# A change to a kernel

A Trainium2 kernel in raw Bass. Each change is traced through the code before it is run; then its result is given, and at the end why.

## The inputs

From the reference program:

~~~python
D_MODEL = 1024
BATCH = 1
SEQ = 256
DEPTH = 2
N_A_LAYERS = DEPTH // 2
N_B_LAYERS = DEPTH - N_A_LAYERS
POOL_WINDOWS = (2, 4, 8, 16)
N_POOL_GROUPS = len(POOL_WINDOWS)
POOL_GROUP = D_MODEL // N_POOL_GROUPS
HEAD_DIM = 64
N_HEADS = D_MODEL // HEAD_DIM
MOBA_BLOCK = 256
MOBA_TOPK = 3
Q_BLOCK = 128
NUM_BUCKETS = 32
MAX_DISTANCE = 128
D_FF = -(-8 * D_MODEL // (3 * 256)) * 256
EPS = 1e-6
DEPTH_2 = 1
CTX_LEN = 256
GRID_W = 64
HG_HEADS = 4
HG_DK = 128
HG_DV = 128
HG_KEY_WIDTH = HG_HEADS * HG_DK
HG_WIDTH = HG_HEADS * HG_DV
HG_CHUNK = 16
CM_CHUNK = 128
CM_GROUPS = 4
CM_WIDTH = 512
CM_GROUP_DIM = CM_WIDTH // CM_GROUPS
ROWS_PER_CHUNK = CM_CHUNK // GRID_W
SPLIT_IDX = (HG_KEY_WIDTH, 2 * HG_KEY_WIDTH, 3 * HG_KEY_WIDTH, 3 * HG_KEY_WIDTH + HG_WIDTH,
             3 * HG_KEY_WIDTH + 2 * HG_WIDTH, 3 * HG_KEY_WIDTH + 2 * HG_WIDTH + 2 * CM_WIDTH)
D_IN = 3 * HG_KEY_WIDTH + 2 * HG_WIDTH + 2 * CM_WIDTH + 2 * D_MODEL
N_EXPERTS = 64
TOP_K = 8
def setup_inputs(seed=0):
    out = dict(first_inputs(seed))
    for name, value in second_inputs(seed + 1).items():
        if name != "x":
            out[name + "_2"] = value
    return out
def setup_inputs(seed=0):
    import zlib
    import numpy as np
    out = dict(_drawn_inputs(seed))
    spreads = {}
    factors = {'ctx_2': 4.952,
     'c_ctx_2': 5.013,
     'g_post_ffn_2': 4.032,
     'lb_logits_2': 6.733,
     'g_hgrn_out_2': 2.775,
     'cm_ln_b_2': 5.651}
    for name, (base, spread) in spreads.items():
        noise = np.random.default_rng([zlib.crc32(name.encode()), seed]).standard_normal(out[name].shape)
        drawn = base * np.exp(spread * noise) if base else spread * noise
        out[name] = jnp.asarray(drawn.astype(out[name].dtype))
    for name, factor in factors.items():
        out[name] = (out[name] * factor).astype(out[name].dtype)
    return out
~~~

## The kernel

This version passes the check below. Parts that the changes do not touch are left out, as marked.

~~~python
import math
from contextlib import ExitStack, contextmanager
import numpy as np
import concourse.bass as bass
from concourse import mybir
P = 128
T = 256
NT = T // P
D = 1024
KD = D // P
D_FF = 2816
HID = 256
FFN_UNITS = D_FF // HID
EXPERTS = 64
MOE_UNITS = EXPERTS + 1
GROUPS = 8
HEADS = 16
# ... lines 18 to 21 left out
GLA_HEADS = 4
CHUNK = 16
CM = 512
# ... lines 25 to 37 left out
NFEAT = _at
# ... lines 39 to 51 left out
NCONST = _at
def constants():
# ... lines 54 to 66 left out
    levels = [inner]
# ... lines 68 to 80 left out
    causal = np.repeat((u <= t).astype(np.int32)[:, None, :], GLA_HEADS, axis=1).reshape(P, GLA_HEADS * P)
# ... lines 82 to 88 left out
class Pos:
# ... lines 90 to 94 left out
    def add(self, name, k=1):
        self.n[name] = self.n.get(name, 0) + k
    @contextmanager
    def loop(self, eng, times, per):
# ... lines 99 to 103 left out
        for name, v in self.n.items():
            d = v - start.get(name, 0)
            assert d == per.get(name, 0), (name, d)
            self.n[name] = v + d * (times - 1)
def program(nc, stream, x, ctx, feat, rows, consts, pool_c, causal_c, buckets_c, rel_bias, w_router, w_spatial, out):
    f32, f32r, i32 = mybir.dt.float32, mybir.dt.float32r, mybir.dt.int32
    ALU, ACT = mybir.AluOpType, mybir.ActivationFunctionType
    AXX = mybir.AxisListType.X
    es = ExitStack()
    with es:
        size = 207 * 1024
        es.enter_context(nc.sbuf_tensor("slab", [P, size // 4], f32))
        slab_at = nc.sbuf_base - size
        def place(start, *wanted):
            made = []
            for name, shape, *dt in wanted:
                n = 4 * int(np.prod(shape[1:]))
                assert start + n <= size, (name, start, n)
# ... lines 122 to 132 stand in the diff
            phase, ("a_hi", [P, NT, HID], f32r), ("a_lo", [P, NT, HID], f32r), ("a_tok", [P, NT, HID]),
            ("sg", [P, NT, HID]))
        pool_m, pool_s, oneh, rb, rv, _ = place(
            unit_end, ("pool_m", [P, 4 * T + 4 * P]), ("pool_s", [P, D]), ("oneh", [BUCKETS, 384]),
            ("rb", [BUCKETS, HEADS]), ("rv", [HEADS, 384]))
        q_even, q_odd, kT, v_tok, pt0, pt1, pr_odd, mx, rs, rr, att_end = place(
            phase, ("q_even", [P, KD, T]), ("q_odd", [P, KD, T]), ("kT", [P, KD, T]), ("v_tok", [P, NT, D]),
            ("pt0", [P, 4, T]), ("pt1", [P, 4, P]), ("pr_odd", [P, 12 * P]), ("mx", [P, 2, 8]), ("rs", [P, 2, 8]),
            ("rr", [P, 8]))
        h2_hi, h2_lo, _ = place(att_end, ("h2_hi", [P, KD, T], f32r), ("h2_lo", [P, KD, T], f32r))
        ada_out, end = place(att_end, ("ada_out", [4, 6 * D]))
        bias, _ = place(size - 4 * HEADS * T, ("bias", [P, HEADS, T]))
        assert end <= size - 4 * HEADS * T
        fin_g, _ = place(unit_end, ("fin_g", [P, D]))
        tail = (size - 4 * (2 * 512 + 2 * D + NT * MOE_UNITS) - 64) // 32 * 32
        s0, gt1, gt2, comb, _ = place(
            tail, ("s0", [P, 2, 512]), ("gt1", [P, D]), ("gt2", [P, D]), ("comb", [P, NT, MOE_UNITS]))
        lb, oml, lbend = place(phase, ("lb", [P, 2, 512]), ("oml", [P, 2, 512]))
        zk, zf, zv, zq, ex, ki_at = place(
            lbend, ("zk", [P, 2, NT, 512]), ("zf", [P, 2, NT, 512]), ("zv", [P, 2, NT, 512]),
            ("zq", [P, 2, NT, 512]), ("ex", [P, 4, GLA_HEADS, P]))
# ... lines 154 to 172 stand in the diff
            ("gsc", [P, NT, 8]), ("gm8", [P, NT, 8]), ("gkeep", [P, NT, 8]), ("gkeep2", [P, NT, 8]),
            ("t64", [P, NT, EXPERTS]), ("wsum", [P, NT]))
        ps = es.enter_context(nc.psum_tensor("ps", [P, 8, 512], f32))
        scratch = nc.dram_tensor("bias_scratch", (HEADS, P, 384), f32, kind="Internal").ap()
        def const(name, rows_=P):
            a, b = CONST[name]
            return cst[0:rows_, a:b]
        def vec(name):
            a, b = FEAT[name]
            return ft[:, a:b]
        ident = const("ident")
# ... lines 184 to 190 left out
        def sem(name):
            assert name not in names
            names.add(name)
            return es.enter_context(nc.semaphore(name))
        loaded = [sem(f"loaded{i}") for i in range(RAW // 2)]
        hi_ready, lo_ready, piece_used = sem("hi_ready"), sem("lo_ready"), sem("piece_used")
        g_free = sem("g_free")
        x_ready, rms_ready, xn_ready = sem("x_ready"), sem("rms_ready"), sem("xn_ready")
        t_done, h_hi, h_lo = sem("t_done"), sem("h_hi"), sem("h_lo")
        silu_ready, act_ready, act_t, act_hi = sem("silu_ready"), sem("act_ready"), sem("act_t"), sem("act_hi")
        dve_step, act_step = sem("dve_step"), sem("act_step")
        in_x, in_first, in_second, in_fin, in_gate, in_ctx, in_merge, in_router = (
            sem("in_x"), sem("in_first"), sem("in_second"), sem("in_fin"), sem("in_gate"), sem("in_ctx"), sem("in_merge"), sem("in_router"))
        bias_mm, bias_rows, bias_out, bias_in = sem("bias_mm"), sem("bias_rows"), sem("bias_out"), sem("bias_in")
        q_zero = sem("q_zero")
        s_done, p_raw, p_exp, p_ready, pt_done, pt0_ready, pt1_ready, pv_done, o_hi, o_lo = (
            sem("s_done"), sem("p_raw"), sem("p_exp"), sem("p_ready"), sem("pt_done"), sem("pt0_ready"),
            sem("pt1_ready"), sem("pv_done"), sem("o_hi"), sem("o_lo"))
        lb_diff, lb_ready, pool_step = sem("lb_diff"), sem("lb_ready"), sem("pool_step")
        c_silu, ad_ready, ada_copied, mod_mm, gate_mm, mod_ready, gate_ready = (
            sem("c_silu"), sem("ad_ready"), sem("ada_copied"), sem("mod_mm"), sem("gate_mm"), sem("mod_ready"),
            sem("gate_ready"))
        gates_done = sem("gates_done")
        sig_ready, f_ready, log_ready, k_ready = (
            sem("sig_ready"), sem("f_ready"), sem("log_ready"), sem("k_ready"))
        flip_mm, flip_ready = sem("flip_mm"), sem("flip_ready")
        cx_r, cx_exp, cx_k, cx_s, cx_ready = sem("cx_r"), sem("cx_exp"), sem("cx_k"), sem("cx_s"), sem("cx_ready")
# ... lines 218 to 224 stand in the diff
        zero_ready, ats_zero = sem("zero_ready"), sem("ats_zero")
        r_w, r_mm, r_sig = sem("r_w"), sem("r_mm"), sem("r_sig")
        res_ready, stored = sem("res_ready"), sem("stored")
        XR_POOL, XR_FFN0, XR_WO, XR_FFN1, XR_FIN, XR_MIX = 2, 4, 6, 8, 10, 12
        LOADS = stream.shape[0]
# ... lines 230 to 233 left out
        def kc(d, t):
            return ex[:, 2 * d + t, :, :].rearrange("p h n -> p (h n)")
        block = es.enter_context(nc.Block())
        @block.sync
        def _(sp):
# ... lines 239 to 243 left out
            sp.dma_start(x_tok[:, :, :], x.rearrange("(t p) d -> p t d", p=P)).then_inc(in_x, 16)
            sp.dma_start(cst[:, :], consts).then_inc(in_first, 16)
            sp.dma_start(ft[:, :], feat).then_inc(in_first, 16)
# ... lines 247 to 258 left out
            sp.dma_start(out.rearrange("(t p) d -> p t d", p=P), x_tok[:, :, :]).then_inc(stored, 16)
            sp.wait_ge(stored, 16)
        @block.gpsimd
        def _(pool):
            def row(dst, name):
                a, b = ROWS[name]
                return pool.dma_start(dst, rows[0:1, a:b].partition_broadcast(P))
            nc.gpsimd.memset(eps[:, :], EPS).then_inc(zero_ready, 1)
            nc.gpsimd.memset(zero[:, :].bitcast(f32), 0.0).then_inc(zero_ready, 1)
            pool.wait_ge(in_first, 48)
            row(pool_s[:, :], "pool_scale").then_inc(in_second, 16)
            pool.dma_start(oneh[:, :], buckets_c).then_inc(in_second, 16)
            pool.dma_start(rb[:, :], rel_bias).then_inc(in_second, 16)
            pool.dma_start(causal[:, :, :].rearrange("p h k -> p (h k)"), causal_c).then_inc(in_second, 16)
# ... lines 273 to 275 left out
            shifted = bass.AP(tensor=scratch.tensor, offset=scratch.offset + P - 1,
                              ap=[[384 - 1, P], [P * 384, HEADS], [1, T]])
            pool.dma_start(bias[:, :, :], shifted).then_inc(bias_in, 16)
            pool.wait_ge(x_ready, XR_FFN0)
            nc.gpsimd.memset(q_even[DH:, :, :], 0.0).then_inc(q_zero, 1)
            nc.gpsimd.memset(q_odd[0:DH, :, :], 0.0).then_inc(q_zero, 1)
            pool.wait_ge(x_ready, XR_WO)
            row(fin_g[:, :], "final_norm").then_inc(in_fin, 16)
            pool.dma_start(ctx_tok[:, :, :], ctx.rearrange("(t p) d -> p t d", p=P)).then_inc(in_ctx, 16)
# ... lines 285 to 290 stand in the diff
            for g, dst in enumerate((gt1, gt2)):
                nc.gpsimd.tensor_tensor(dst[:, :], dst[:, :], gate_rows[:, g, :], ALU.add).then_inc(pool_step, 1)
                pool.wait_ge(pool_step, g + 1)
# ... lines 294 to 303 stand in the diff
        @block.tensor
        def _(pe):
            pos = Pos()
            def three(o, l_hi, l_lo, r_hi, r_lo, start, stop, shared=False):
                pe.matmul(o, l_hi, r_hi, start=start, stop=False, skip_group_check=shared)
# ... lines 309 to 313 left out
            def done(last):
                last.then_inc(piece_used, 1)
# ... lines 316 to 323 left out
            def chunk(hi, lo, kts=tuple(range(KD)), banks=None, waits=True):
                if banks is None:
                    free_fill()
                    b = pos.n.get("fill", 0) % 2
                    banks = (2 * b, 2 * b + 1)
                    pos.add("fill")
                for j in range(len(kts) // 2):
                    slot = piece()
                    for jj in range(2):
                        k = kts[2 * j + jj]
                        if waits:
                            wait_h(k)
                        for t in range(NT):
                            c = slice(jj * 512, (jj + 1) * 512)
                            last = three(ps[:, banks[t], :], hi[tok(k, t)], lo[tok(k, t)], w_hi[:, slot, c],
                                         w_lo[:, slot, c], k == kts[0], k == kts[-1])
                    done(last)
# ... lines 341 to 358 left out
            def norm_t(parts=1):
                for j in range(4):
                    for kk in range(2):
                        for t in range(NT):
                            if j % (4 // parts) == 0 and kk == 0:
                                pe.wait_ge(xn_ready, pos("xn", NT * (j * parts // 4) + t + 1))
# ... lines 365 to 426 left out
            pe.wait_ge(xn_ready, 2)
# ... lines 428 to 505 left out
            def modulation(c):
                if c:
                    pe.wait_ge(ada_copied, c)
                for k in range(KD):
                    if k % 2 == 0:
                        slot = piece()
                    cols = slice((k % 2) * 512, (k % 2 + 1) * 512)
# ... lines 513 to 538 left out
            for c in range(2):
                chunk(x_hi, x_lo, banks=(4 + c, 6 + c), waits=False)
# ... lines 541 to 568 left out
            for _ in range(2):
                chunk(x_hi, x_lo)
            pe.wait_ge(g_free, pos("fill"))
            pe.wait_ge(cx_ready, 2)
            for r, (src, at) in enumerate(((xn, 1), (zv, 1), (zq, 2))):
                if at == 2:
                    pe.wait_ge(silu_g, 1)
                for t in range(NT):
                    s_ = xn[:, t, 0:512] if r == 0 else src[:, 0, t, :]
                    last = pe.matmul(ps[:, 2 * r + 1 - t, :], const("flip"), s_, start=True, stop=True)
                last.then_inc(flip_mm, 1)
            pe.wait_ge(flip_ready, 3)
            for g in range(4):
                d, a = g // 2, g % 2
                if g:
                    pe.wait_ge(sc_end, g)
# ... lines 585 to 591 stand in the diff
                                     start=True, stop=True)
                last.then_inc(sc_e, 1)
                for h in range(GLA_HEADS):
                    c = slice(h * P, (h + 1) * P)
# ... lines 596 to 601 stand in the diff
                pe.wait_ge(sc_m, 9 * (g + 1))
                for h in range(GLA_HEADS):
                    c0 = h * P
                    last = pe.matmul(ps[:, 7, c0:c0 + P], ki[:, h, :], ex[:, 0, h, :], start=True, stop=True,
                                     skip_group_check=True)
                    for lev, half in enumerate((CHUNK, 2 * CHUNK, 4 * CHUNK), 1):
                        for s in range(0, P, 2 * half):
                            last = pe.matmul(ps[s:s + half, 7, c0 + s + half:c0 + s + 2 * half],
                                             ex[:, lev, h, s:s + half], ex[:, lev, h, s + half:s + 2 * half],
                                             start=True, stop=True, skip_group_check=True)
                last.then_inc(sc_at, 1)
                if a == 0:
                    pe.wait_ge(sc_kk, d + 1)
                    for h in range(GLA_HEADS):
                        c = slice(h * P, (h + 1) * P)
                        last = pe.matmul(ps[:, 3, c], kh[:, c], zv[:, d, 0, c], start=True, stop=True)
                    last.then_inc(sc_u, 1)
# ... lines 619 to 643 stand in the diff
                for g in range(GLA_HEADS):
# ... lines 645 to 650 stand in the diff
            for t in range(NT):
                for h in range(GLA_HEADS):
                    last = pe.transpose(ps[:, 4 + h // 2, (h % 2) * T + t * P:(h % 2) * T + (t + 1) * P],
                                        u_tok[:, t, h * P:(h + 1) * P], ident)
            last.then_inc(m_bt, 1)
            chunk(x_hi, x_lo)
            pos.add("h", 8)
            pe.wait_ge(m_blo, 1)
            for c in range(2):
                chunk(g_hi, g_lo, (0, 1, 2, 3), (4 + 2 * c, 5 + 2 * c), waits=False)
                if c == 0:
                    pe.wait_ge(g_free, pos("fill"))
                chunk(g_hi, g_lo, (4, 5, 6, 7), (c, 2 + c), waits=False)
            norm_t(2)
            for k in range(KD):
                wait_h(k)
            for c in range(2):
                chunk(x_hi, x_lo, banks=(4 + c, 6 + c), waits=False)
# ... lines 669 to 681 left out
        def _(act):
            pos = Pos()
            def step(ins):
                ins.then_inc(act_step, 1)
                pos.add("step")
                act.wait_ge(act_step, pos("step"))
            def prep(k):
                for _ in range(k):
# ... lines 690 to 697 left out
                    if pos.i is not None or n >= RING:
                        act.wait_ge(piece_used, pos("piece", 1 - RING))
                    nc.scalar.activation(w_hi[:, n % RING, :], raw[:, n % RAW, :], ACT.Copy).then_inc(hi_ready, 1)
                    pos.add("piece")
            def ahead():
                prep(min(pos.n.get("pe", 0) + RING, N_PIECES) - pos.n.get("piece", 0))
            def root(parts, version=None, div=D):
# ... lines 705 to 708 left out
                nc.scalar.activation(rms[:, :], ss[:, :], ACT.Sqrt, scale=1.0 / div, bias=eps[:, :]).then_inc(
                    rms_ready, 1)
            def norm_hi(targets):
                for n, (dst, gain, shift) in enumerate(targets):
                    for j in range(4):
# ... lines 714 to 717 left out
                        for k in (2 * j, 2 * j + 1):
                            src = ps[:, 4 + j, (k % 2) * T:(k % 2 + 1) * T]
                            if gain is None:
                                ins = nc.scalar.activation(dst[:, k, :], src, ACT.Copy)
                            elif shift is None:
                                ins = nc.scalar.activation(dst[:, k, :], src, ACT.Copy, scale=gain[:, k:k + 1])
                            else:
                                ins = nc.scalar.activation(dst[:, k, :], src, ACT.Identity, scale=gain[:, k:k + 1],
                                                           bias=shift[:, k:k + 1])
                            ins.then_inc(h_hi, 1)
                    pos.add("h", 8)
                pos.add("t_done", 4)
            def unit_silu(b):
                act.wait_ge(piece_used, pos("pe"))
                if pos.i is not None or pos.n.get("act", 0) > 0:
                    act.wait_ge(act_ready, pos("act"))
                for t in range(NT):
                    nc.scalar.activation(sg[:, t, :], ps[:, 2 * b + t, 0:HID], ACT.Silu).then_inc(silu_ready, 1)
# ... lines 736 to 763 left out
            def gates(zf, d, z):
                act.wait_ge(g_free, Z0 + z)
                step(nc.scalar.activation(zk[:, d, :, :], zf[:, d, :, :], ACT.Sigmoid, scale=-1.0))
                nc.scalar.activation(zf[:, d, :, :], zf[:, d, :, :], ACT.Sigmoid).then_inc(sig_ready, 1)
            def log(zf, d, n):
                act.wait_ge(f_ready, n)
                nc.scalar.activation(zf[:, d, :, :], zf[:, d, :, :], ACT.Ln).then_inc(log_ready, 1)
# ... lines 771 to 780 left out
            nc.scalar.activation(csil[:, :, :].rearrange("p k c -> p (k c)"), vec("c"), ACT.Silu).then_inc(c_silu, 1)
# ... lines 782 to 785 left out
            def after_chunks(k):
                for _ in range(k):
                    pos.add("pe", 4)
                    ahead()
# ... lines 790 to 825 left out
            nc.scalar.activation(lb[:, :, :], lbr[:, :, 0, :], ACT.Sigmoid).then_inc(lb_ready, 1)
# ... lines 827 to 836 left out
            for d in range(2):
                act.wait_ge(cx_r, d + 1)
                for t in range(NT):
                    nc.scalar.activation(kc(d, t), ps[:, 4 + 2 * d + t, :], ACT.Exp).then_inc(cx_exp, 1)
            after_chunks(3)
            gates(zf, 0, 7)
            nc.scalar.activation(zq[:, 0, :, :], zq[:, 0, :, :], ACT.Silu).then_inc(silu_g, 1)
            log(zf, 0, 3)
            act.wait_ge(flip_ready, 1)
            step(nc.scalar.activation(zk[:, 1, :, :], zf[:, 1, :, :], ACT.Sigmoid, scale=-1.0))
            nc.scalar.activation(zf[:, 1, :, :], zf[:, 1, :, :], ACT.Sigmoid).then_inc(sig_ready, 1)
            log(zf, 1, 4)
            for g in range(4):
                d, a = g // 2, g % 2
                if g:
# ... lines 852 to 895 stand in the diff
            norm_hi([(x_hi, None, None)])
            for _ in range(2):
                pos.add("pe", 4)
                ahead()
            act.wait_ge(piece_used, pos("pe"))
            root([ps[:, 4 + 2 * t:6 + 2 * t, :].rearrange("p a b -> p (a b)") for t in range(NT)])
            root([x_tok[:, t, :] for t in range(NT)], XR_MIX)
            norm_hi([(x_hi, gains[:, 2, :], mod[:, 24:, 0])])
            act.wait_ge(r_mm, 1)
            nc.scalar.activation(sc[:, :, :], ps[:, 0:2, 0:EXPERTS], ACT.Sigmoid).then_inc(r_sig, 1)
            units(32, 0)
            act.wait_ge(piece_used, pos("pe"))
            root([ps[:, 4 + 2 * t:6 + 2 * t, :].rearrange("p a b -> p (a b)") for t in range(NT)])
        @block.vector
        def _(dve):
            pos = Pos()
            def step(ins):
                ins.then_inc(dve_step, 1)
                pos.add("step")
                dve.wait_ge(dve_step, pos("step"))
            def prep(k):
                for _ in range(k):
                    n = pos.n.get("piece", 0)
                    dve.wait_ge(hi_ready, pos("piece", 1))
                    nc.vector.tensor_tensor(w_lo[:, n % RING, :], raw[:, n % RAW, :],
                                            w_hi[:, n % RING, :].bitcast(f32), ALU.subtract).then_inc(lo_ready, 1)
                    pos.add("piece")
            def ahead():
                prep(min(pos.n.get("pe", 0) + RING, N_PIECES) - pos.n.get("piece", 0))
            def inverse():
                dve.wait_ge(rms_ready, pos("rms", 1))
                pos.add("rms")
                step(nc.vector.reciprocal(rstd[:, :], rms[:, :]))
            def norm_x(src):
                inverse()
                for t in range(NT):
                    nc.vector.tensor_scalar(xn[:, t, :], src[:, t, :], rstd[:, t:t + 1], None,
                                            ALU.mult).then_inc(xn_ready, 1)
            def norm_lo(targets):
                for dst_hi, dst, gain, shift in targets:
                    for k in range(KD):
# ... lines 937 to 939 left out
                        if gain is None:
                            ins = nc.vector.tensor_tensor(dst[:, k, :], src, high, ALU.subtract)
                        elif shift is None:
                            ins = nc.vector.scalar_tensor_tensor(dst[:, k, :], src, gain[:, k:k + 1], high, ALU.mult,
                                                                 ALU.subtract)
                        else:
# ... lines 946 to 950 left out
                            ins = nc.vector.tensor_tensor(dst[:, k, :], tmp, high, ALU.subtract)
                        ins.then_inc(h_lo, 1)
# ... lines 953 to 955 left out
            def add_residual():
                dve.wait_ge(piece_used, pos("pe"))
                for t in range(NT):
                    nc.vector.tensor_tensor(x_tok[:, t, :], x_tok[:, t, :], wide(t), ALU.add).then_inc(x_ready, 1)
            def unit_act(b, weight):
                for t in range(NT):
                    dve.wait_ge(silu_ready, pos("act", t + 1))
                    up = ps[:, 2 * b + t, HID:2 * HID]
                    if weight is None:
                        ins = nc.vector.tensor_tensor(a_tok[:, t, :], sg[:, t, :], up, ALU.mult)
                    else:
                        ins = nc.vector.scalar_tensor_tensor(a_tok[:, t, :], sg[:, t, :], comb[:, t, weight], up,
                                                             ALU.mult, ALU.mult)
                    ins.then_inc(act_ready, 1)
# ... lines 970 to 997 left out
            def copy_queries(c):
                b = pos.n["fill"] % 2
                pos.add("fill")
                dve.wait_ge(piece_used, pos("pe"))
                k = slice(4 * c, 4 * c + 4)
                for r, dst in ((slice(0, DH), q_even), (slice(DH, P), q_odd)):
                    ins = nc.vector.tensor_copy(dst[r, k, :], ps[r, 2 * b:2 * b + 2, :].rearrange(
                        "p a (k t) -> p (a k) t", k=2))
                    if r.start:
                        ins.then_inc(g_free, 1)
                    else:
                        step(ins)
            def copy_fill(dst, transposed=False):
                b = pos.n["fill"] % 2
                pos.add("fill")
                dve.wait_ge(piece_used, pos("pe"))
# ... lines 1014 to 1016 left out
                nc.vector.tensor_copy(dst, src).then_inc(g_free, 1)
# ... lines 1018 to 1025 left out
            dve.wait_ge(piece_used, pos("pe"))
            for t in range(NT):
                step(nc.vector.tensor_tensor(xn[:, t, :], ps[:, 2 * t:2 * t + 2, :].rearrange("p a b -> p (a b)"),
                                             pool_s[:, :], ALU.mult))
                nc.vector.tensor_tensor(x_tok[:, t, :], x_tok[:, t, :], xn[:, t, :], ALU.add).then_inc(x_ready, 1)
# ... lines 1031 to 1054 left out
            def raw_scores(b):
# ... lines 1056 to 1060 left out
                for n, (pr, src, rel) in enumerate((
# ... lines 1062 to 1065 left out
                    nc.vector.reduce_max(mx[:, b % 2, 4 * n:4 * n + 4], pr, AXX, negate=True).then_inc(p_raw, 1)
            def copy_modulation(c):
                pos.add("pe", 4)
                ahead()
                dve.wait_ge(piece_used, pos("pe"))
                nc.vector.tensor_copy(ada_out[:, c * 512:(c + 1) * 512], ps[0:4, 7, :]).then_inc(ada_copied, 1)
            raw_scores(0)
            for b in range(4):
# ... lines 1074 to 1078 left out
                nc.vector.tensor_tensor(p1, p1, rr[:, 4:8].unsqueeze(2).to_broadcast([P, 4, T]),
                                        ALU.mult).then_inc(p_ready, 1)
# ... lines 1081 to 1089 left out
                nc.vector.tensor_tensor(x_lo[:, 2 * b:2 * b + 2, :],
                                        ps[:, 6, :].rearrange("p (k t) -> p k t", k=2),
                                        x_hi[:, 2 * b:2 * b + 2, :].bitcast(f32), ALU.subtract).then_inc(o_lo, 1)
# ... lines 1093 to 1101 left out
            for n, (g, m, c) in enumerate((("g_pre_mix", 8, 0), ("g_pre_mix", 8, 1), ("g_pre_ffn", 32, 0))):
                ins = nc.vector.scalar_tensor_tensor(gains[:, n, :], mod[:, m:m + 8, c], 1.0, vec(g), ALU.add, ALU.mult)
                if n < 2:
                    step(ins)
                else:
                    ins.then_inc(mod_ready, 1)
# ... lines 1108 to 1124 left out
            for t in range(NT):
                nc.vector.scalar_tensor_tensor(x_tok[:, t, :], x_tok[:, t, :], rstd[:, t:t + 1], fin_g[:, :],
                                               ALU.mult, ALU.mult).then_inc(x_ready, 1)
            def take(dst):
                pos.add("pe", 4)
                ahead()
                b = pos.n["fill"] % 2
                pos.add("fill")
                dve.wait_ge(piece_used, pos("pe"))
                nc.vector.tensor_copy(dst, ps[:, 2 * b:2 * b + 2, :]).then_inc(g_free, 1)
# ... lines 1135 to 1159 left out
            for d in range(2):
                for t in range(NT):
                    dve.wait_ge(cx_exp, 2 * d + t + 1)
                    nc.vector.tensor_tensor(kc(d, t), kc(d, t), zk[:, d, t, :], ALU.mult).then_inc(cx_k, 1)
# ... lines 1164 to 1170 left out
            for r, dst in enumerate((zf, zv, zq)):
                dve.wait_ge(flip_mm, r + 1)
                nc.vector.tensor_copy(dst[:, 1, :, :], ps[:, 2 * r:2 * r + 2, :]).then_inc(flip_ready, 1)
            forget(zf, 1, 4)
            dve.wait_ge(ats_zero, 1)
            for g in range(4):
                d, a = g // 2, g % 2
                dve.wait_ge(sc_t, g + 1)
                dve.wait_ge(sc_x, 9 * (g + 1))
                if a == 0:
                    step(nc.vector.tensor_copy(dt[:, :, :], qp[:, :, P - 1:P]))
                qt = ps[:, 0, :].rearrange("p (h t) -> p h t", h=4)
                kt = ps[:, 1, :].rearrange("p (h t) -> p h t", h=4)
                for dst, src in ((ex[:, 0, :, :], qt), (ki[:, :, :], kt), (qp[:, :, :], qt)):
                    nc.vector.tensor_tensor(dst, dst, src, ALU.mult).then_inc(sc_m, 1)
                for lev, half in enumerate((CHUNK, 2 * CHUNK, 4 * CHUNK), 1):
                    for side, src in ((1, qt), (0, kt)):
# ... lines 1188 to 1193 stand in the diff
                if a == 0:
                    dve.wait_ge(sc_kh, d + 1)
                    nc.vector.tensor_tensor(kh[:, :], kh[:, :], zk[:, d, 0, :], ALU.mult).then_inc(sc_kk, 1)
                    dve.wait_ge(sc_u, d + 1)
                    for h in range(GLA_HEADS):
                        c = slice(h * P, (h + 1) * P)
# ... lines 1200 to 1209 stand in the diff
            sq8 = sq[:, :, :].rearrange("p t (h n) -> p (t h) n", h=GLA_HEADS)
# ... lines 1211 to 1250 stand in the diff
                    c = slice(g * P, (g + 1) * P)
                    ins = nc.vector.scalar_tensor_tensor(u_tok[:, t, c], ps[:, 6 + t, c], ft[:, bs + g:bs + g + 1],
                                                         u_tok[:, t, c], ALU.add, ALU.mult)
                    if t == 1 and g == 3:
# ... lines 1255 to 1265 stand in the diff
                    ahead()
# ... lines 1267 to 1276 stand in the diff
                ahead()
            def gated_residual(gate, ready):
                inverse()
                for t in range(NT):
                    step(nc.vector.scalar_tensor_tensor(xn[:, t, :], wide(t), rstd[:, t:t + 1], gate[:, :], ALU.mult,
                                                        ALU.mult))
                    nc.vector.tensor_tensor(x_tok[:, t, :], x_tok[:, t, :], xn[:, t, :], ALU.add).then_inc(ready, 1)
            gated_residual(gt1, x_ready)
            norm_x(x_tok)
# ... lines 1286 to 1289 left out
            norm_lo([(x_hi, x_lo, gains[:, 2, :], mod[:, 24:, 0])])
# ... lines 1291 to 1321 left out
def kernel(**inputs):
    import concourse.bacc as _bacc
    from concourse.bass_utils import run_bass_kernel_spmd as _run
    nc, arrays, _ = assemble(_bacc, inputs)
    r = _run(nc, [arrays], core_ids=[0])
    return r.results[0]["out_dram"].reshape(1, T, D)
def stream_of(a):
    pieces = []
    def cols(w, c0, width=512):
# ... lines 1331 to 1350 left out
    for c in range(4):
        cols(a["w_kv"], c * 512)
    for c in range(2):
        cols(a["w_q"][0], c * 512)
    for c in range(ADA_CHUNKS):
        cols(a["w_ada_2"][0], c * 512)
    for c in range(2):
        cols(a["w_o"][0], c * 512)
    ffn(1)
# ... lines 1360 to 1366 stand in the diff
        cols(a["w_branch_b_2"][0], c * 512)
    for c in range(2):
        cols(a["w_out_2"][0], c * 512)
    egu, edn = a["w_expert_gu_2"][0], a["w_expert_down_2"][0]
    units([(egu[e], 0, HID) for e in range(EXPERTS)] + [(a["w_shared_gu_2"][0], 0, HID)],
          [(edn[e], 0) for e in range(EXPERTS)] + [(a["w_shared_down_2"][0], 0)])
# ... lines 1373 to 1376 left out
def layouts(a):
    consts, pool, causal, buckets = constants()
    feat = np.zeros((P, NFEAT), np.float32)
# ... lines 1380 to 1418 left out
~~~

## The check

Each version is built for the chip and then run in the instruction-level simulator with its race detector on. The run must end, and the outputs must be finite and agree with the reference within bounds. A version can fail by a data race, a semaphore race, a deadlock, NaN or inf, wrong values, a read of memory that it has not written, or a refusal by the build. The simulator fills memory that was never written with NaN and refuses most reads of bytes that still belong to an earlier tile.

## Change 1, to the kernel above

~~~diff
--- before.py
+++ after.py
@@ -122,11 +122,11 @@
                 made.append(nc.alloc_sbuf_tensor_at(name, shape, dt[0] if dt else f32, offset=slab_at + start))
                 start += (n + 31) // 32 * 32
             return (*made, start)
-        (raw, w_hi, w_lo, x_tok, x_hi, x_lo, xn, cst, causal, ft, eps, zero, ss, rms, rstd, mod, gains, csil, ad,
-         phase) = place(
+        raw, w_hi, w_lo, x_tok, x_hi, x_lo, xn_at = place(
             0, ("raw", [P, RAW, PIECE]), ("w_hi", [P, RING, PIECE], f32r), ("w_lo", [P, RING, PIECE], f32r),
-            ("x_tok", [P, NT, D]), ("x_hi", [P, KD, T], f32r), ("x_lo", [P, KD, T], f32r), ("xn", [P, NT, D]),
-            ("cst", [P, NCONST]), ("causal", [P, GLA_HEADS, P], i32), ("ft", [P, NFEAT]), ("eps", [P, 1]),
+            ("x_tok", [P, NT, D]), ("x_hi", [P, KD, T], f32r), ("x_lo", [P, KD, T], f32r))
+        (xn, cst, causal, ft, eps, zero, ss, rms, rstd, mod, gains, csil, ad, phase) = place(
+            xn_at, ("xn", [P, NT, D]), ("cst", [P, NCONST]), ("causal", [P, GLA_HEADS, P], i32), ("ft", [P, NFEAT]), ("eps", [P, 1]),
             ("zero", [P, P], f32r), ("ss", [P, 2]), ("rms", [P, 2]), ("rstd", [P, 2]), ("mod", [P, 48, 2]),
             ("gains", [P, 3, KD]), ("csil", [P, KD, 2]), ("ad", [P, KD, 4], f32r))
         a_hi, a_lo, a_tok, sg, unit_end = place(
@@ -154,19 +154,23 @@
         ki, qp, ats, kh, s1, dt, o_dir_at = place(
             ki_at, ("ki", [P, GLA_HEADS, P]), ("qp", [P, GLA_HEADS, P]), ("ats", [P, GLA_HEADS, P]),
             ("kh", [P, 512]), ("s1", [P, GLA_HEADS, P]), ("dt", [P, GLA_HEADS, 1]))
-        o_dir, end = place(o_dir_at, ("o_dir", [P, 2, NT, 512]))
-        assert end <= tail
+        o_dir, o_dir_end = place(o_dir_at, ("o_dir", [P, 2, NT, 512]))
         zf_c, _ = place(o_dir_at, ("zf_c", [P, 2, NT, 512]))
         zv_c, _ = place(ki_at, ("zv_c", [P, NT, 512]))
         lbr, gate_rows, ctx_tok, end = place(
             unit_end + 4 * D, ("lbr", [P, 2, 2, 512]), ("gate_rows", [P, 4, D]), ("ctx_tok", [P, NT, D]))
         assert end <= tail
-        sgl, u_tok, vl, ga, gb, g_hi, g_lo, ln_g, ln_b, wst, sq, st8, st8b, mean, end = place(
-            phase, ("sgl", [P, NT, 512]), ("u_tok", [P, NT, CM]), ("vl", [P, NT, CM]), ("ga", [P, NT, D]),
-            ("gb", [P, NT, D]), ("g_hi", [P, KD, T], f32r), ("g_lo", [P, KD, T], f32r), ("ln_g", [P, CM]),
-            ("ln_b", [P, CM]), ("wst", [P, GLA_HEADS, P]), ("sq", [P, NT, CM]), ("st8", [P, 8]), ("st8b", [P, 8]),
-            ("mean", [P, 2]))
-        assert end <= lbend + 4 * (8 * 1024 + 9 * 512)
+        sgl, u_tok, end = place(phase, ("sgl", [P, NT, 512]), ("u_tok", [P, NT, CM]))
+        assert end <= lbend
+        vl, ga0, _ = place(xn_at, ("vl", [P, NT, CM]), ("ga0", [P, NT, 512]))
+        sq, ga1, gb0, gb1, g_hi, g_lo, end = place(
+            lbend, ("sq", [P, NT, CM]), ("ga1", [P, NT, 512]), ("gb0", [P, NT, 512]), ("gb1", [P, NT, 512]),
+            ("g_hi", [P, KD, T], f32r), ("g_lo", [P, KD, T], f32r))
+        assert end <= o_dir_at
+        ln_g, ln_b, wst, st8, st8b, mean, end = place(
+            o_dir_end, ("ln_g", [P, CM]), ("ln_b", [P, CM]), ("wst", [P, GLA_HEADS, P]), ("st8", [P, 8]),
+            ("st8b", [P, 8]), ("mean", [P, 2]))
+        assert end <= tail
         (wr, wr_hi, wr_lo, br, sc, sel, best, gsc, gm8, gkeep, gkeep2, t64, wsum, _) = place(
             unit_end, ("wr", [P, KD, EXPERTS]), ("wr_hi", [P, KD, EXPERTS], f32r), ("wr_lo", [P, KD, EXPERTS], f32r),
             ("br", [P, EXPERTS]), ("sc", [P, NT, EXPERTS]), ("sel", [P, NT, EXPERTS]), ("best", [P, NT, 8, 8]),
@@ -218,7 +222,7 @@
         (sc_e, sc_t, sc_x, sc_m, sc_at, sc_ats, sc_r, sc_kh, sc_kk, sc_u, sc_o, sc_end, sc_flip, sc_sum) = (
             sem(n) for n in ("sc_e", "sc_t", "sc_x", "sc_m", "sc_at", "sc_ats", "sc_r", "sc_kh", "sc_kk", "sc_u",
                              "sc_o", "sc_end", "sc_flip", "sc_sum"))
-        silu_g, gelu_r, gate_r = sem("silu_g"), sem("gelu_r"), sem("gate_r")
+        silu_g, gelu_r, gate_r, side_free = sem("silu_g"), sem("gelu_r"), sem("gate_r"), sem("side_free")
         (m_ms, m_rms, m_a, m_at, m_ahi, m_alo, m_v, m_z, m_b, m_bt, m_bhi, m_blo) = (
             sem(n) for n in ("m_ms", "m_rms", "m_a", "m_at", "m_ahi", "m_alo", "m_v", "m_z", "m_b", "m_bt", "m_bhi",
                              "m_blo"))
@@ -285,6 +289,9 @@
             for k, name in enumerate(("gt1_b", "gt2_b", "g_post_mix", "g_post_ffn")):
                 row(gate_rows[:, k, :], name).then_inc(in_gate, 16)
             row(lbr[:, :, :, :].rearrange("p a b c -> p (a b c)"), "lb").then_inc(in_gate, 16)
+            row(ln_g[:, :], "ln_g").then_inc(in_merge, 16)
+            row(ln_b[:, :], "ln_b").then_inc(in_merge, 16)
+            pool.dma_start(wst[:, :, :].rearrange("p g q -> p (g q)"), w_spatial).then_inc(in_merge, 16)
             pool.wait_ge(in_gate, 80)
             nc.gpsimd.tensor_tensor(lbr[:, :, 0, :], lbr[:, :, 0, :], lbr[:, :, 1, :], ALU.subtract).then_inc(lb_diff, 1)
             pool.wait_ge(gate_ready, 1)
@@ -294,10 +301,6 @@
                 nc.gpsimd.tensor_tensor(dst[:, :], dst[:, :], gate_rows[:, 2 + g, :], ALU.mult).then_inc(gates_done, 1)
             pool.wait_ge(cx_ready, 2)
             nc.gpsimd.memset(ats[:, :, :], 0.0).then_inc(ats_zero, 1)
-            pool.wait_ge(sc_sum, 2)
-            row(ln_g[:, :], "ln_g").then_inc(in_merge, 16)
-            row(ln_b[:, :], "ln_b").then_inc(in_merge, 16)
-            pool.dma_start(wst[:, :, :].rearrange("p g q -> p (g q)"), w_spatial).then_inc(in_merge, 16)
             pool.wait_ge(x_ready, XR_MIX)
             pool.dma_start(wr[:, :, :].rearrange("p k e -> p (k e)"), w_router).then_inc(in_router, 16)
             row(br[:, :], "b_router").then_inc(in_router, 16)
@@ -585,7 +588,9 @@
                 pe.wait_ge(log_ready, 3 + d)
                 pe.wait_ge(k_ready, 3 + d)
                 for h in range(GLA_HEADS):
-                    pe.matmul(ps[:, 2 + h, :], zf[:, d, a, h * P:(h + 1) * P], const("levels"), start=True,
+                    if h >= 2:
+                        pe.wait_ge(sc_x, 9 * g + 2 * (h - 1))
+                    pe.matmul(ps[:, 2 + h % 2, :], zf[:, d, a, h * P:(h + 1) * P], const("levels"), start=True,
                               stop=True).then_inc(sc_e, 1)
                 for h in range(GLA_HEADS):
                     last = pe.matmul(ps[:, 6, h * P:(h + 1) * P], zf[:, d, a, h * P:(h + 1) * P], const("prefix"),
@@ -596,6 +601,9 @@
                     pe.transpose(ps[:, 0, c], zq[:, d, a, c], ident)
                     last = pe.transpose(ps[:, 1, c], zk[:, d, a, c], ident)
                 last.then_inc(sc_t, 1)
+                if g:
+                    pe.wait_ge(side_free, g)
+                chunk(x_hi, x_lo, banks=(4, 5))
                 if a == 0:
                     pe.wait_ge(sc_x, 9 * (g + 1))
                     pe.matmul(ps[:, 2, :], const("after"), zf[:, d, 0, :], start=True, stop=True).then_inc(sc_r, 1)
@@ -619,25 +627,16 @@
                 pe.wait_ge(sc_ats, g + 1)
                 for h in range(GLA_HEADS):
                     c = slice(h * P, (h + 1) * P)
-                    pe.matmul(ps[:, 4, c], ats[:, h, :], zv[:, d, a, c], start=True, stop=False)
+                    pe.matmul(ps[:, 0, c], ats[:, h, :], zv[:, d, a, c], start=True, stop=False)
                     state = s0[:, d, c] if a == 0 else s1[:, h, :]
-                    last = pe.matmul(ps[:, 4, c], qp[:, h, :], state, start=False, stop=True)
+                    last = pe.matmul(ps[:, 0, c], qp[:, h, :], state, start=False, stop=True)
                 last.then_inc(sc_o, 1)
             pe.wait_ge(sc_end, 4)
             for t in range(NT):
-                last = pe.matmul(ps[:, 5 + 1 - t, :], const("flip"), o_dir[:, 1, t, :], start=True, stop=True)
+                last = pe.matmul(ps[:, 2 + 1 - t, :], const("flip"), o_dir[:, 1, t, :], start=True, stop=True)
             last.then_inc(sc_flip, 1)
             pe.wait_ge(sc_sum, 2)
-            for _ in range(3):
-                chunk(x_hi, x_lo)
-            pe.wait_ge(m_a, 1)
-            for t in range(NT):
-                for h in range(GLA_HEADS):
-                    last = pe.transpose(ps[:, 4 + h // 2, (h % 2) * T + t * P:(h % 2) * T + (t + 1) * P],
-                                        o_dir[:, 0, t, h * P:(h + 1) * P], ident)
-            last.then_inc(m_at, 1)
-            for _ in range(2):
-                chunk(x_hi, x_lo)
+            chunk(x_hi, x_lo)
             pe.wait_ge(in_merge, 48)
             pe.wait_ge(m_v, 1)
             for t in range(NT):
@@ -645,6 +644,13 @@
                     c = slice(g * P, (g + 1) * P)
                     last = pe.matmul(ps[:, 6 + t, c], wst[:, g, :], vl[:, t, c], start=True, stop=True)
             last.then_inc(m_z, 1)
+            pe.wait_ge(m_a, 1)
+            pe.wait_ge(side_free, 4)
+            for t in range(NT):
+                for h in range(GLA_HEADS):
+                    last = pe.transpose(ps[:, 4 + h // 2, (h % 2) * T + t * P:(h % 2) * T + (t + 1) * P],
+                                        o_dir[:, 0, t, h * P:(h + 1) * P], ident)
+            last.then_inc(m_at, 1)
             chunk(x_hi, x_lo)
             pe.wait_ge(m_b, 1)
             pe.wait_ge(m_alo, 1)
@@ -852,44 +858,42 @@
                     act.wait_ge(sc_end, g)
                 for h in range(GLA_HEADS):
                     act.wait_ge(sc_e, 5 * g + h + 1)
-                    nc.scalar.activation(ex[:, :, h, :], ps[:, 2 + h, :].rearrange("p (l t) -> p l t", l=4),
+                    nc.scalar.activation(ex[:, :, h, :], ps[:, 2 + h % 2, :].rearrange("p (l t) -> p l t", l=4),
                                          ACT.Exp).then_inc(sc_x, 1)
-                    nc.scalar.activation(ki[:, h, :], ps[:, 2 + h, 0:P], ACT.Exp, scale=-1.0).then_inc(sc_x, 1)
+                    nc.scalar.activation(ki[:, h, :], ps[:, 2 + h % 2, 0:P], ACT.Exp, scale=-1.0).then_inc(sc_x, 1)
                 act.wait_ge(sc_e, 5 * g + 5)
                 nc.scalar.activation(qp[:, :, :], ps[:, 6, :].rearrange("p (h t) -> p h t", h=4),
                                      ACT.Exp).then_inc(sc_x, 1)
                 if a == 0:
                     act.wait_ge(sc_r, d + 1)
                     nc.scalar.activation(kh[:, :], ps[:, 2, :], ACT.Exp).then_inc(sc_kh, 1)
-            act.wait_ge(sc_sum, 2)
-            def function(c, dst, fn, ready):
+                after_chunks(1)
+                dst, fn, ready = ((vl, ACT.Gelu_apprx_tanh, gelu_r), (u_tok, ACT.Gelu_apprx_tanh, gelu_r),
+                                  (sgl, ACT.Silu, silu_g), (ga0, ACT.Sigmoid, gate_r))[g]
+                act.wait_ge(side_free, g + 1)
+                nc.scalar.activation(dst[:, :, :], dst[:, :, :], fn).then_inc(ready, 1)
+                if g == 2:
+                    act.wait_ge(m_ms, 1)
+                    nc.scalar.activation(rms[:, :], ss[:, :], ACT.Sqrt, scale=1.0 / CM, bias=eps[:, :]
+                                         ).then_inc(m_rms, 1)
+            def function(c, dst):
                 act.wait_ge(g_free, Z0 + 8 + c)
-                nc.scalar.activation(dst, dst, fn).then_inc(ready, 1)
-            act.wait_ge(m_ms, 1)
+                nc.scalar.activation(dst[:, :, :], dst[:, :, :], ACT.Sigmoid).then_inc(gate_r, 1)
+            act.wait_ge(m_ms, 2)
             nc.scalar.activation(st8b[:, :], st8[:, :], ACT.Sqrt, scale=1.0 / P, bias=eps[:, :]).then_inc(m_rms, 1)
             after_chunks(1)
-            function(0, sgl[:, :, :], ACT.Silu, silu_g)
-            after_chunks(1)
-            function(1, u_tok[:, :, :], ACT.Gelu_apprx_tanh, gelu_r)
-            after_chunks(1)
-            function(2, vl[:, :, :], ACT.Gelu_apprx_tanh, gelu_r)
+            function(0, ga1)
             act.wait_ge(m_at, 1)
             ga_, _ = FEAT["g_hgrn"]
             nc.scalar.activation(g_hi[:, 0:4, :], ps[:, 4:6, :].rearrange("p a (h t) -> p (a h) t", h=2), ACT.Copy,
                                  scale=ft[:, ga_:ga_ + 1]).then_inc(m_ahi, 1)
             after_chunks(1)
-            act.wait_ge(m_ms, 2)
-            nc.scalar.activation(rms[:, :], ss[:, :], ACT.Sqrt, scale=1.0 / CM, bias=eps[:, :]).then_inc(m_rms, 1)
-            function(3, ga[:, :, 0:512], ACT.Sigmoid, gate_r)
-            after_chunks(1)
-            function(4, ga[:, :, 512:], ACT.Sigmoid, gate_r)
-            after_chunks(1)
-            function(5, gb[:, :, 0:512], ACT.Sigmoid, gate_r)
+            function(1, gb0)
             act.wait_ge(m_bt, 1)
             nc.scalar.activation(g_hi[:, 4:8, :], ps[:, 4:6, :].rearrange("p a (h t) -> p (a h) t", h=2),
                                  ACT.Copy).then_inc(m_bhi, 1)
             after_chunks(1)
-            function(6, gb[:, :, 512:], ACT.Sigmoid, gate_r)
+            function(2, gb1)
             for _ in range(4):
                 pos.add("pe", 2)
                 ahead()
@@ -1188,6 +1192,10 @@
                         dst = ex[:, lev, :, :].rearrange("p h (b s u) -> p h b s u", s=2, u=half)[:, :, :, side, :]
                         part = src.rearrange("p h (b s u) -> p h b s u", s=2, u=half)[:, :, :, side, :]
                         nc.vector.tensor_tensor(dst, dst, part, ALU.mult).then_inc(sc_m, 1)
+                pos.add("pe", 4)
+                ahead()
+                dve.wait_ge(piece_used, pos("pe"))
+                nc.vector.tensor_copy((vl, u_tok, sgl, ga0)[g][:, :, :], ps[:, 4:6, :]).then_inc(side_free, 1)
                 dve.wait_ge(sc_at, g + 1)
                 nc.vector.copy_predicated(ats[:, :, :], causal[:, :, :],
                                           ps[:, 7, :].rearrange("p (h t) -> p h t", h=4)).then_inc(sc_ats, 1)
@@ -1200,10 +1208,30 @@
                         step(nc.vector.scalar_tensor_tensor(s1[:, h, :], s0[:, d, c], dt[:, h, :], ps[:, 3, c],
                                                             ALU.mult, ALU.add))
                 dve.wait_ge(sc_o, g + 1)
-                nc.vector.tensor_copy(o_dir[:, d, a, :], ps[:, 4, :]).then_inc(sc_end, 1)
+                nc.vector.tensor_copy(o_dir[:, d, a, :], ps[:, 0, :]).then_inc(sc_end, 1)
+                if g == 1:
+                    dve.wait_ge(gelu_r, 1)
+                    step(nc.vector.reduce_sum(mean[:, :], vl[:, :, :], AXX))
+                    step(nc.vector.tensor_scalar(mean[:, :], mean[:, :], -1.0 / CM, None, ALU.mult))
+                    for t in range(NT):
+                        step(nc.vector.tensor_scalar(vl[:, t, :], vl[:, t, :], mean[:, t:t + 1], None, ALU.add))
+                    step(nc.vector.tensor_tensor(sq[:, :, :], vl[:, :, :], vl[:, :, :], ALU.mult))
+                    nc.vector.reduce_sum(ss[:, :], sq[:, :, :], AXX).then_inc(m_ms, 1)
+                if g == 2:
+                    dve.wait_ge(in_merge, 48)
+                    dve.wait_ge(m_rms, 1)
+                    step(nc.vector.reciprocal(rstd[:, :], rms[:, :]))
+                    for t in range(NT):
+                        step(nc.vector.scalar_tensor_tensor(vl[:, t, :], vl[:, t, :], rstd[:, t:t + 1], ln_g[:, :],
+                                                            ALU.mult, ALU.mult))
+                        ins = nc.vector.tensor_tensor(vl[:, t, :], vl[:, t, :], ln_b[:, :], ALU.add)
+                        if t == 0:
+                            step(ins)
+                        else:
+                            ins.then_inc(m_v, 1)
             dve.wait_ge(sc_flip, 1)
             for t in range(NT):
-                nc.vector.tensor_tensor(o_dir[:, 0, t, :], o_dir[:, 0, t, :], ps[:, 5 + t, :],
+                nc.vector.tensor_tensor(o_dir[:, 0, t, :], o_dir[:, 0, t, :], ps[:, 2 + t, :],
                                         ALU.add).then_inc(sc_sum, 1)
             o = o_dir[:, 0, :, :]
             o8 = o.rearrange("p t (h n) -> p (t h) n", h=GLA_HEADS)
@@ -1211,40 +1239,19 @@
             dve.wait_ge(sc_sum, 2)
             step(nc.vector.tensor_tensor(sq[:, :, :], o, o, ALU.mult))
             nc.vector.reduce_sum(st8[:, :], sq8, AXX).then_inc(m_ms, 1)
-            dve.wait_ge(m_rms, 1)
+            dve.wait_ge(m_rms, 2)
             step(nc.vector.reciprocal(st8b[:, :], st8b[:, :]))
             step(nc.vector.tensor_tensor(o8, o8, st8b[:, :].unsqueeze(2).to_broadcast([P, 8, P]), ALU.mult))
-            take(sgl[:, :, :])
             dve.wait_ge(silu_g, 2)
             nc.vector.tensor_tensor(o, o, sgl[:, :, :], ALU.mult).then_inc(m_a, 1)
-            take(u_tok[:, :, :])
-            take(vl[:, :, :])
+            take(ga1[:, :, :])
             gh, _ = FEAT["g_hgrn"]
             dve.wait_ge(m_ahi, 1)
             nc.vector.scalar_tensor_tensor(g_lo[:, 0:4, :], ps[:, 4:6, :].rearrange("p a (h t) -> p (a h) t", h=2),
                                            ft[:, gh:gh + 1], g_hi[:, 0:4, :].bitcast(f32), ALU.mult,
                                            ALU.subtract).then_inc(m_alo, 1)
+            dve.wait_ge(m_z, 1)
             dve.wait_ge(gelu_r, 2)
-            dve.wait_ge(in_merge, 48)
-            step(nc.vector.reduce_sum(mean[:, :], vl[:, :, :], AXX))
-            step(nc.vector.tensor_scalar(mean[:, :], mean[:, :], -1.0 / CM, None, ALU.mult))
-            for t in range(NT):
-                step(nc.vector.tensor_scalar(vl[:, t, :], vl[:, t, :], mean[:, t:t + 1], None, ALU.add))
-            step(nc.vector.tensor_tensor(sq[:, :, :], vl[:, :, :], vl[:, :, :], ALU.mult))
-            nc.vector.reduce_sum(ss[:, :], sq[:, :, :], AXX).then_inc(m_ms, 1)
-            take(ga[:, :, 0:512])
-            dve.wait_ge(m_rms, 2)
-            step(nc.vector.reciprocal(rstd[:, :], rms[:, :]))
-            for t in range(NT):
-                step(nc.vector.scalar_tensor_tensor(vl[:, t, :], vl[:, t, :], rstd[:, t:t + 1], ln_g[:, :], ALU.mult,
-                                                    ALU.mult))
-                ins = nc.vector.tensor_tensor(vl[:, t, :], vl[:, t, :], ln_b[:, :], ALU.add)
-                if t == 0:
-                    step(ins)
-                else:
-                    ins.then_inc(m_v, 1)
-            take(ga[:, :, 512:])
-            dve.wait_ge(m_z, 1)
             bs, _ = FEAT["b_spatial"]
             for t in range(NT):
                 for g in range(GLA_HEADS):
@@ -1255,11 +1262,11 @@
                         ins.then_inc(m_b, 1)
                     else:
                         step(ins)
-            take(gb[:, :, 0:512])
+            take(gb0[:, :, :])
             dve.wait_ge(m_bhi, 1)
             nc.vector.tensor_tensor(g_lo[:, 4:8, :], ps[:, 4:6, :].rearrange("p a (h t) -> p (a h) t", h=2),
                                     g_hi[:, 4:8, :].bitcast(f32), ALU.subtract).then_inc(m_blo, 1)
-            take(gb[:, :, 512:])
+            take(gb1[:, :, :])
             for c in range(2):
                 for _ in range(2):
                     pos.add("pe", 2)
@@ -1267,10 +1274,11 @@
                 dve.wait_ge(gate_r, 3 + c)
                 dve.wait_ge(piece_used, pos("pe"))
                 cols = slice(c * 512, (c + 1) * 512)
+                ga, gb = ((ga0, gb0), (ga1, gb1))[c]
                 for t in range(NT):
                     for bank, gate in ((4 + 2 * c + t, ga), (c + 2 * t, gb)):
-                        step(nc.vector.tensor_tensor(gate[:, t, cols], gate[:, t, cols], ps[:, bank, :], ALU.mult))
-                    nc.vector.tensor_tensor(xn[:, t, cols], ga[:, t, cols], gb[:, t, cols], ALU.add).then_inc(xn_ready, 1)
+                        step(nc.vector.tensor_tensor(gate[:, t, :], gate[:, t, :], ps[:, bank, :], ALU.mult))
+                    nc.vector.tensor_tensor(xn[:, t, cols], ga[:, t, :], gb[:, t, :], ALU.add).then_inc(xn_ready, 1)
             norm_lo([(x_hi, x_lo, None, None)])
             for _ in range(2):
                 pos.add("pe", 4)
@@ -1360,7 +1368,7 @@
     w_in = a["w_in_2"][0]
     for c in (1, 2, 3):
         cols(w_in, c * 512)
-    for c in (1, 2, 3, 0, 4, 5, 6, 7, 8, 9, 10):
+    for c in (1, 2, 3, 0, 6, 5, 4, 7, 8, 9, 10):
         cols(w_in, c * 512)
     for c in range(2):
         cols(a["w_branch_a_2"][0], c * 512)
~~~

### Trace

1. Hunks in order.
 - Placement: `xn` is placed separately from `xn_at`.
 - `vl` and `ga0` lie over `xn`; `sgl` and `u_tok` over `lb` and `oml`; `sq`, `ga1`, `gb0`, `gb1`, `g_hi`, `g_lo` over `zk..zq`; `ln_g`, `ln_b`, `wst`, `st8`, `st8b`, `mean` after `o_dir`.
 - New semaphore `side_free`.
 - Pool: the three `in_merge` DMAs move ahead of `in_gate` 80.
 - PE: level matmuls use banks 2 and 3 only; a chunk into banks 4, 5 per `g`; output in bank 0; flips in 2, 3; three later chunks; the A transposes move after `m_z`.
 - ACT: `after_chunks(1)` and a side function per `g`; square roots reordered.
 - DVE: side copy per `g`, layer norm at `g` = 1 and 2, three takes, split gates.
 - Stream: order 6, 5, 4, 7, 8, 9, 10.

2. Stream against destinations. `(vl, u_tok, sgl, ga0)[g]` receives column blocks 6, 5, 4, 7. The old takes gave 4 to `sgl`, 5 to `u_tok`, 6 to `vl`, 7 and 8 to `ga`. Blocks 8, 9, 10 go to `ga1`, `gb0`, `gb1`. There are 4+3 chunks on PE, 4+3 advances of `pe` on DVE, and 4+3 `after_chunks` on ACT. Every block reaches its old meaning.

3. Space. `lbend` = phase+8192, `ki_at` = lbend+40960, `o_dir_at` = lbend+51232, `o_dir_end` = phase+67616. The new tail items add 3·2048+3·32 = 6240, giving phase+73856 ≤ tail = 199072, so phase ≤ 125216. The passing assertion on `ada_out` already needs phase+69792 ≤ 195584, so phase ≤ 125792. Only 576 bytes separate these bounds, but RAW, RING, NCONST and NFEAT are left out, so the total cannot be formed. `sq..g_lo` is 32768 bytes, below `o_dir_at`. `sgl`+`u_tok` is exactly 8192, so `end <= lbend` holds.

4. Early `ln_g` load: whose bytes are these? `att_end` = phase+45216, and `ada_out` runs to phase+69792. `ln_g` starts at phase+67616, hence over columns 5600 and up of `ada_out`, the last gate. Pool has passed `pool.wait_ge(x_ready, XR_WO)`. That count comes from DVE after the w_o matmuls, so every PE read of `ada_out` issued before w_o is complete, since matmuls finish in program order. The gate matmuls lie in omitted lines. The printed DVE order computes `gains` from `mod` directly after attention, which suggests modulation precedes w_o, but the gate half is unproved. `bias`, which may share the upper bytes, is dead after attention.

5. Banks 2 and 3 in the level loop. At h=2 PE waits 9g+2 and at h=3 9g+4; ACT adds two per head, after reading `ps[:, 2 + h % 2, :]`. For g=0 these are 2 and 4, for g=3 29 and 31. For the first write of the next g, `pe.wait_ge(sc_end, g)` covers the `s1` read of bank 3, and DVE waited on `sc_kh`, which covers ACT's bank 2 read. At g=0 `flip_ready` 3 frees the banks.

6. Banks 4 and 5. At g=0 the flip data was copied (`flip_ready` 3). Later, `pe.wait_ge(side_free, g)` follows the DVE copy. The A transposes wait for `side_free` 4. The B transposes wait for `m_alo`, after `m_ahi`. Bank 0: PE waited on `sc_m`, so DVE's `qt` reads are over before `ps[:, 0, c]` is written. Each head closes its start/stop group before the next head's start, so cleared bits cost nothing. The flips in 2, 3 come after `sc_end` 4, and bank 2+t holds the reversed tile as 5+t did.

7. Can the in-loop chunk deadlock? PE needs pieces X..X+3 while ACT stands at `sc_r`. The previous `ahead()` prepared up to X+RING, so RING ≥ 4 suffices; its value is omitted. DVE's `ahead()` waits for `hi_ready` from ACT's `after_chunks(1)`, which follows `sc_r`; PE gives `sc_r` after `sc_x`, with no wait on this DVE step. ACT then waits for `side_free` g+1, which DVE gives before `sc_at`. No cycle appears for a=0 or a=1.

8. Layer norm counts. DVE at g=1 waits for `gelu_r` 1, which ACT gives at g=0. `m_ms` 1 leads to `m_rms` 1 in ACT's g=2; DVE waits for it at the end of g=2, after giving `side_free` 3. The second pair is 2 and 2. `silu_g` is 1 from `zq`, 2 from `sgl`. `gate_r` counts `ga0`, `ga1`, `gb0`, `gb1`; waits of 3 and 4 match the pairs used. `function(0..2)` waits on `Z0+8..10`, matching the three takes.

9. Overlaid bytes. `vl` over `xn`: DVE waited for `flip_mm` 3, after PE's reads. `sq` equals `zk[:,0]`, written after `sc_end` 2, when PE and DVE have finished with direction 0. `ga1` is `zk[:,1]`, written after the loop. `u_tok` over `oml` comes at g=1, after DVE's own `forget(zf, 1, 4)`. `g_hi` and `g_lo` over `zv` and `zq` come after `m_at`.

10. Final `xn` write over `ga0`. For c=0, t=1, `xn[:,1,0:512]` covers `ga0[:,0,:]`, already consumed by the t=0 add. For c=1, t=1 it covers `ga0[:,1,:]`, consumed in c=0. `xn[:,0,:]` covers `vl`, whose PE reads ended before `m_z`. No live half is lost.

11. Tail order. PE: chunk, `m_z`, `m_at`, chunk, `m_bt`, chunk. DVE: take, `m_alo`, `m_b`, take, `m_blo`, take. ACT follows the same sequence. `u_tok` is guarded by `gelu_r` 2.

12. Weighing: no printed line gives a failure. The riskiest new access is the `ln_g` DMA over `ada_out`, closed by `XR_WO` if the gate matmuls precede w_o. Next come the unseen space slack and RING. The forecast is a pass, with a data race as the main alternative.

Verdict before the run: it passes the check (chance of passing: 77 in 100).

### Result

The version passed the check.

## Why change 1 passed

A near version failed with a data race:

~~~text
RaceCondition: Single-core race (core 0)
WRITE(ex_102) without proper synchronization with prior op WRITE(mean_127) which is DVE instruction #565, but this WRITE is only synchronized with DVE instructions through #563.
Prior Instruction I-6261 : DVE TensorScalarPtr wait:S[dve_step]>=75 out=[dt.float32@mean_127_set:[[2, 128], [1, 2]]] in=[dt.float32@mean_127_set:[[2, 128], [1, 2]], -0.001953125] op0=AluOpType.mult reverse0=False op1=AluOpType.bypass reverse1=False apply_transpose=False is_tensor_scalar_addr=False is_scalar_tensor_tensor=False is_tensor_tensor_scan=False negate_second_output=False  update:S[dve_step]++1
[cut]
~~~

From that version to this one:

~~~diff
--- before.py
+++ after.py
@@ -164,10 +164,11 @@
         assert end <= lbend
         vl, ga0, _ = place(xn_at, ("vl", [P, NT, CM]), ("ga0", [P, NT, 512]))
-        sq, ga1, gb0, gb1, g_hi, g_lo, st8, st8b, mean, end = place(
+        sq, ga1, gb0, gb1, g_hi, g_lo, end = place(
             lbend, ("sq", [P, NT, CM]), ("ga1", [P, NT, 512]), ("gb0", [P, NT, 512]), ("gb1", [P, NT, 512]),
-            ("g_hi", [P, KD, T], f32r), ("g_lo", [P, KD, T], f32r), ("st8", [P, 8]), ("st8b", [P, 8]),
-            ("mean", [P, 2]))
+            ("g_hi", [P, KD, T], f32r), ("g_lo", [P, KD, T], f32r))
         assert end <= o_dir_at
-        ln_g, ln_b, wst, end = place(o_dir_end, ("ln_g", [P, CM]), ("ln_b", [P, CM]), ("wst", [P, GLA_HEADS, P]))
+        ln_g, ln_b, wst, st8, st8b, mean, end = place(
+            o_dir_end, ("ln_g", [P, CM]), ("ln_b", [P, CM]), ("wst", [P, GLA_HEADS, P]), ("st8", [P, 8]),
+            ("st8b", [P, 8]), ("mean", [P, 2]))
         assert end <= tail
         (wr, wr_hi, wr_lo, br, sc, sel, best, gsc, gm8, gkeep, gkeep2, t64, wsum, _) = place(
~~~

The fragile place is the layer norm that DVE now starts inside the scan. After `sc_end` reaches 2, DVE writes `mean`, `vl`, `sq` and `ss` at `g == 1`, while the same count releases ACT from `act.wait_ge(sc_end, g)` into g = 2. From there ACT's `Exp` writes to `ex`, `ki` and `qp` are unordered with that DVE work, so none of its buffers may share their bytes.

In the near version `sq` to `g_lo` fill lbend to lbend+32768, exactly the span of `zk` to `zq`. `st8`, `st8b` and `mean` then fall on the start of `ex`, with `mean` at lbend+32832. The message names that pair: WRITE(ex_102) against WRITE(mean_127) by DVE instruction #565, whose factor -0.001953125 is `-1.0 / CM`; ACT's write is synchronized only through #563. The assertion `end <= o_dir_at` allowed it, because it bounds space and not lifetime.

The passing version places `mean` through `place(o_dir_end, ...)`, at o_dir_end+6208, past `o_dir` and below `tail`, where the scan writes nothing. `sq` stays on `zk[:, 0]`, last used in direction 0. The rule, that two engines' writes to the same bytes need proper synchronization, comes from the message; the addresses come from the code.

On a chip. No chip run of this version is shown, and a pass in the simulator leaves that open.

The trace in hindsight. The forecast was right. Step 9 did most to decide it: it placed `sq` on `zk[:,0]` after `sc_end` 2 and `vl` on the dead `xn`. Step 3 summed the region after `o_dir` correctly (6240 bytes, phase+73856), but no step asked whether `mean`, written at `g == 1`, could meet ACT's g = 2 writes to `ex`, which is what the near version broke.

Steps 3, 4 and 7 rested on left-out lines: the value of phase, the gate matmuls' place before w_o, and RING ≥ 4. The pass settles the space assertion, and shows no reported race on `ada_out` and no hang in this simulator run.

To carry over. When work is moved into a loop that another engine is released to continue, check every small scratch tile it writes, not only the large ones, against the bytes that engine writes in its next trip; an `assert end <=` proves space and not lifetime.
